# A change to a kernel

A Trainium2 kernel in raw Bass. Each change is traced through the code before it is run; then its result is given, and at the end why.

## The inputs

From the reference program:

~~~python
D_MODEL = 2048
BATCH = 1
SEQ = 256
DEPTH = 1
CHUNK = 64
Q_BLOCK = 128
FOX_HEADS = 8
FOX_HEAD_DIM = 128
FOX_WIDTH = FOX_HEADS * FOX_HEAD_DIM
HG_HEADS = 8
HG_KEY_DIM = 128
HG_VAL_DIM = 128
HG_KW = HG_HEADS * HG_KEY_DIM
HG_VW = HG_HEADS * HG_VAL_DIM
PEER_HEADS = 8
PEER_NKEYS = 128
PEER_EXPERTS = PEER_NKEYS * PEER_NKEYS
PEER_DKEY = 256
PEER_HALF = PEER_DKEY // 2
PEER_TOPK = 16
PEER_TOK_BLOCK = 128
EPS = 1e-6
SPLIT_SIZES = (FOX_WIDTH, FOX_WIDTH, FOX_WIDTH, FOX_HEADS,
               HG_KW, HG_KW, HG_VW, HG_VW,
               D_MODEL, D_MODEL)
N_IN = sum(SPLIT_SIZES)
kernel_name = "fox_hgrn2_peer_gated_hybrid"
_drawn_inputs = setup_inputs
def setup_inputs(seed: int = 0) -> dict:
    key = jax.random.key(seed)
    ks = jax.random.split(key, 16)
    f32 = jnp.float32
    nrm = lambda k, shape, s: (jax.random.normal(k, shape, f32) * s)
    return {
        "x": nrm(ks[0], (BATCH, SEQ, D_MODEL), 1.0),
        "norm1_g": 1.0 + nrm(ks[1], (DEPTH, D_MODEL), 0.02),
        "w_in": nrm(ks[2], (DEPTH, D_MODEL, N_IN), D_MODEL ** -0.5),
        "fox_f_bias": 2.0 + nrm(ks[3], (DEPTH, FOX_HEADS), 0.1),
        "hg_lb_logits": nrm(ks[4], (DEPTH + 1, HG_KW), 0.1),
        "hg_norm_g": 1.0 + nrm(ks[5], (DEPTH, HG_VW), 0.02),
        "w_a_up": nrm(ks[6], (DEPTH, FOX_WIDTH, D_MODEL), FOX_WIDTH ** -0.5),
        "w_b_up": nrm(ks[7], (DEPTH, HG_VW, D_MODEL), HG_VW ** -0.5),
        "w_o": nrm(ks[8], (DEPTH, D_MODEL, D_MODEL), D_MODEL ** -0.5),
        "norm2_g": 1.0 + nrm(ks[9], (DEPTH, D_MODEL), 0.02),
        "peer_wq": nrm(ks[10], (DEPTH, D_MODEL, PEER_HEADS * PEER_DKEY), D_MODEL ** -0.5),
        "peer_keys": nrm(ks[11], (DEPTH, PEER_HEADS, 2, PEER_NKEYS, PEER_HALF), PEER_HALF ** -0.5),
        "peer_u": nrm(ks[12], (DEPTH, PEER_EXPERTS, D_MODEL), D_MODEL ** -0.5),
        "peer_v": nrm(ks[13], (DEPTH, PEER_EXPERTS, D_MODEL), (PEER_HEADS * PEER_TOPK) ** -0.5),
        "norm_f_g": 1.0 + nrm(ks[14], (D_MODEL,), 0.02),
    }
def setup_inputs(seed=0):
    import zlib
    import numpy as np
    out = dict(_drawn_inputs(seed))
    spreads = {}
    factors = {'norm1_g': 4.518,
     'fox_f_bias': 3.882,
     'hg_lb_logits': 8.0,
     'hg_norm_g': 21.357,
     'norm2_g': 64.0,
     'norm_f_g': 7.763}
    for name, (base, spread) in spreads.items():
        noise = np.random.default_rng([zlib.crc32(name.encode()), seed]).standard_normal(out[name].shape)
        drawn = base * np.exp(spread * noise) if base else spread * noise
        out[name] = __import__('jax').numpy.asarray(drawn.astype(out[name].dtype))
    for name, factor in factors.items():
        out[name] = (out[name] * factor).astype(out[name].dtype)
    return out
~~~

## The kernel

This version passes the check below. Parts that the changes do not touch are left out, as marked.

~~~python
import numpy as np
import concourse.bass as bass
from concourse import mybir
from contextlib import ExitStack
P = 128
S = 256
NT = S // P
D = 2048
KD = D // P
H = 8
HW = H * P
GW = 512
# ... lines 13 to 15 left out
TOPK = 16
NSEL = H * TOPK
# ... lines 18 to 22 left out
COL_GB = COL_GA + D
G_HQF, G_HIG, G_FQK, G_FV, G_GA, G_AUP, G_GB, G_WO, G_WQ, G_END = 0, 4, 8, 12, 14, 18, 22, 30, 34, 38
UK = 4
def units_of(g):
    narrow = G_AUP <= g < G_GB or (G_GB <= g < G_WO and (g - G_GB) % 2)
    return (HW if narrow else D) // P // UK
UNIT0 = [sum(units_of(i) for i in range(g)) for g in range(G_END + 1)]
LEVELS = 8
MASKED = LEVELS - 1
SLOTS = 8
# ... lines 33 to 38 stand in the diff
VHALF = (slice(0, 768), slice(768, DW))
VPIECES = (((0, 512), (512, 768)), ((768, 1024), (1024, DW)))
BLOCKS = P
BATCHES = P // SC
CRING = 5
RAWS = 3
PIECES = 4
SPREAD_FROM, SPREAD_TWICE = 35, 57
IJ_GROUP = 45
# ... lines 48 to 62 left out
    uses += [(f"score{n}", n % 2) for n in range(4)]
    return uses
USES = scratch_uses()
def half_of(name):
    return dict(USES)[name]
def use_number(name):
    half, count = half_of(name), 0
    for other, h in USES:
        count += h == half
# ... lines 72 to 78 stand in the diff
    return range(min(BATCHES, first), min(BATCHES, first + (g >= SPREAD_FROM) + (g >= SPREAD_TWICE)))
def parts(g):
    first = 3 + g + (g + 3) // 4
    return range(min(56, first), min(56, first + 1 + (g % 4 == 0)))
def maker(n):
    return "dve" if n % PLACES == 7 else "act" if n % PLACES == 3 else "pool"
def halves(a, size):
    blocks = a.rearrange("p (n u h) -> p n u h", u=2, h=size // 2)
    return blocks[:, :, 0, :], blocks[:, :, 1, :]
class Chain:
    def __init__(self, engine, sem):
        self.engine, self.sem, self.n, self.turn = engine, sem, 0, 0
    def link(self, instruction):
        self.n += 1
        instruction.then_inc(self.sem, 1)
        self.engine.wait_ge(self.sem, self.n + self.turn)
# ... lines 95 to 99 left out
def build(nc, x, norm1_g, w_in, fox_f_bias, hg_lb_logits, hg_norm_g, w_a_up, w_b_up, w_o, norm2_g,
# ... lines 101 to 112 left out
    u_rows = peer_u.rearrange("l e d -> (l e) d")
    ctx = ExitStack()
    with ctx:
        def sb(name, shape, dt=fp32):
            return ctx.enter_context(nc.sbuf_tensor(name, shape, dt))
        def sem(name):
            return ctx.enter_context(nc.semaphore(name))
        ident = sb("ident", [P, P])
        fox_mask = sb("fox_mask", [P, S])
# ... lines 122 to 131 left out
        gsum = sb("gsum", [P, 2, H])
        KB = 256
        arena_at = (nc.sbuf_base + 31) // 32 * 32
        sb("arena", [P, 202 * KB])
        def at(name, kib, shape, dt=fp32):
            return nc.alloc_sbuf_tensor_at(name, [P, *shape], dt, offset=arena_at + int(kib * 1024))
        X = at("X", 0, [NT, D])
        hT_hi = at("hT_hi", 16, [KD, S], f32r)
        hT_lo = at("hT_lo", 32, [KD, S], f32r)
# ... lines 141 to 147 stand in the diff
        N1 = at("N1", 112, [NT, D])
        ob_hi = at("ob_hi", 112, [H, S], f32r)
        ob_lo = at("ob_lo", 120, [H, S], f32r)
        Z2 = at("Z2", 128, [16 * S])
        h2T_lo = at("h2T_lo", 128, [KD, S], f32r)
        ya_hi = at("ya_hi", 128, [H, S], f32r)
        ya_lo = at("ya_lo", 136, [H, S], f32r)
        V1 = at("V1", 144, [NT * HW])
        T1 = at("T1", 152, [16 * S])
        T2 = at("T2", 168, [16 * S])
        A2 = at("A2", 184, [3 * HW])
        masks = at("masks", 196, [LEVELS, P])
        weight_of1 = at("weight_of1", 32, [P, P])
        weight_of = [[at(f"weight_of0_{q}", kib, [P // PIECES, P]) for q, kib in enumerate((16, 128, 144, 168))],
                     [weight_of1[:, q * P // PIECES:(q + 1) * P // PIECES, :] for q in range(PIECES)]]
        v_raw = [at(f"v_raw{n}", kib, [DW]) for n, kib in enumerate((112, 117.5, 105))]
        v_hi, v_lo = at("v_hi", 184, [2, DW], f32r), at("v_lo", 160, [DW], f32r)
        e_hi, e_lo = at("e_hi", 97, [2, NT, 2 * P], f32r), at("e_lo", 101, [2, NT, 2 * P], f32r)
        gain_f = at("gain_f", 16, [D])
        starts = [at(f"starts{n}", kib, [CW]) for n, kib in enumerate((123, 125.5, 195, 197.5, 165.5))]
        ff_room = at("ff_room", 200, [2 * KB])
        room = [0]
        def carve(name, *shape, dt=fp32):
            lo, room[0] = room[0], room[0] + int(np.prod(shape)) * 4
            assert room[0] <= 16 * 1024
            return nc.alloc_sbuf_tensor_at(name, [P, *shape], dt, offset=arena_at + 96 * 1024 + lo)
        weight, gate, hid = carve("weight", NT, NSEL), carve("gate", NSEL), carve("hid", 4, NSEL)
        ijT, gateT = carve("ijT", NT, 2, P), carve("gateT", NT, P)
        hot_a, hot_b = carve("hot_a", 2, SC, P), carve("hot_b", 2, SC, P)
        hot_a1 = [at(f"hot_a1_{n}", kib, [SC, P]) for n, kib in enumerate((160, 162, 164, 166, 184, 188, 190, 192))]
        spot = [0]
        def spare(name, *shape, dt=fp32):
            lo, spot[0] = spot[0], spot[0] + int(np.prod(shape)) * 4
            assert spot[0] <= 12 * 1024
            return nc.alloc_sbuf_tensor_at(name, [P, *shape], dt, offset=arena_at + 184 * 1024 + lo)
        topv, topf, topi = spare("topv", 16, TOPK), spare("topf", 16, TOPK), spare("topi", 16, TOPK, dt=u32)
        best = spare("best", NT, NSEL)
        expert = at("expert", 200, [NT, NSEL], u32)
        bpos, bposf, rest = spare("bpos", 3, NSEL, dt=u32), spare("bposf", 3, NSEL), spare("rest", 2 * P)
        ij = spare("ij", NT, 2, NSEL)
        q_hg, k_hg = Z1[:, 0:8 * S], Z1[:, 8 * S:16 * S]
        o_hg = Z1[:, 0:8 * S].rearrange("p (t f) -> p t f", t=NT)
        hg_v, hg_gate = N1[:, :, 0:HW], N1[:, :, HW:D]
        fqT = Z2[:, 0:8 * S].rearrange("p (h s) -> p h s", h=H)
        fkT = Z2[:, 8 * S:16 * S].rearrange("p (h s) -> p h s", h=H)
        pqT = T2[:, D:2 * D].rearrange("p (a u s) -> p a u s", a=2, s=S)
# ... lines 194 to 197 left out
        gain1 = T1[:, 0:D]
# ... lines 199 to 203 left out
        gain2 = T1[:, 0:D]
        cand, hot = at("cand", 196, [2 * S]), at("hot", 198, [2 * S])
# ... lines 206 to 212 left out
        acc = ctx.enter_context(nc.psum_tensor("acc", [P, 2, 2 * GW], fp32))
# ... lines 214 to 217 left out
        unit_done, group_done = sem("unit_done"), sem("group_done")
# ... lines 219 to 223 left out
        r_ready, h2_ready = sem("r_ready"), sem("h2_ready")
# ... lines 225 to 232 left out
        ff_in, ff_abs, ff_exp = sem("ff_in"), sem("ff_abs"), sem("ff_exp")
        ff_log, c_ready, attn_ready, q_scaled = sem("ff_log"), sem("c_ready"), sem("attn_ready"), sem("q_scaled")
        fv_ready, gain_free, hg_gain_in = sem("fv_ready"), sem("gain_free"), sem("hg_gain_in")
        o_ready, ob_ready, ob_hi_ready, ob_split = sem("o_ready"), sem("ob_ready"), sem("ob_hi_ready"), sem("ob_split")
        logit_ready, exp_ready, p_ready = sem("logit_ready"), sem("exp_ready"), sem("p_ready")
        pT_ready, ya_in, ya_hi_ready, ya_split = sem("pT_ready"), sem("ya_in"), sem("ya_hi_ready"), sem("ya_split")
        ga_ready, gb_ready, gb_used = sem("ga_ready"), sem("gb_ready"), sem("gb_used")
        merged_hi, merged_split = sem("merged_hi"), sem("merged_split")
        keys_in, gain2_in, gain_f_in, keys_copied, q_copied = sem("keys_in"), sem("gain2_in"), sem("gain_f_in"), sem("keys_copied"), sem("q_copied")
# ... lines 242 to 249 stand in the diff
        a_dist, a_ready, b_hot_ready, hot_used, scattered = (
            sem("a_dist"), [sem("a_ready0"), sem("a_ready1_pool"), sem("a_ready1_dve"), sem("a_ready1_act")], sem("b_hot_ready"), sem("hot_used"), sem("scattered"))
        start_landed = [sem(f"start_landed{j}") for j in range(CRING)]
        x_added = sem("x_added")
        v_landed = [sem(f"v_landed{j}") for j in range(RAWS)]
        e_hi_ready, e_ready, v_hi_ready, v_ready, v_used = (
            sem("e_hi_ready"), sem("e_ready"), sem("v_hi_ready"), sem("v_ready"), sem("v_used"))
        y_summed, y_ready, out_done = sem("y_summed"), sem("y_ready"), sem("out_done")
        block = ctx.enter_context(nc.Block())
        @block.sync
        def _(sp):
# ... lines 261 to 290 left out
            load_loop(G_WQ, 4, wq_d, 0)
# ... lines 292 to 303 left out
            for n in range(2 * NT):
                t, cols = n // 2, slice(n % 2 * D // 2, (n % 2 + 1) * D // 2)
# ... lines 306 to 309 left out
        def _(pool):
# ... lines 311 to 314 left out
            steps.link(g.memset(fox_mask[:, :], 0.0))
            g.affine_select(out=ident[:, :], in_=ident[:, :], compare_op=ALU.not_equal, fill=1.0, base=0,
                            pattern=[[-1, P]], channel_multiplier=1).then_inc(consts_ready, 1)
            steps.link(g.affine_select(out=fox_mask[:, P:S], in_=fox_mask[:, P:S], compare_op=ALU.is_ge,
# ... lines 319 to 350 left out
                else:
                    last = g.tensor_copy(e_up, b_up)
                last.then_inc(diff_ready, 1)
            pool.wait_ge(gain_free, 1)
            pool.dma_start(hg_gain, hg_norm_g.partition_broadcast(P).rearrange("q l f -> q (l f)")
                           ).then_inc(hg_gain_in, 16)
            pool.wait_ge(ya_split, 2)
            pool.dma_start(keys_sb, keys_d).then_inc(keys_in, 16)
# ... lines 359 to 384 stand in the diff
                if maker(n) == "pool":
                    pool.wait_ge(hot_used, 2 + BATCHES + n - PLACES + 1)
                    pool.sem_inc(granted, 1)
                    for c in range(SC):
                        last = g.tensor_scalar(hot_a1[n % PLACES][:, c, :], iota_p, ijT[:, 1, 0, n * SC + c:n * SC + c + 1],
                                               None, ALU.is_equal)
                    last.then_inc(a_ready[1], 1)
            pool.wait_ge(h_used, 2)
            for s in range(NT * NSEL):
                if s == NSEL:
# ... lines 395 to 402 left out
                pool.indirect_dma_start(starts[s % CRING][:, :], None, v_gather[:, :],
                                        bass.IndirectOffsetOnAxis(ap=expert[:, s // NSEL, s % NSEL:s % NSEL + 1], axis=0)
                                        ).then_inc(start_landed[s % CRING], 16)
        @block.scalar
        def _(act):
            a = nc.scalar
            def hi(g, m, i=0, per=0):
# ... lines 410 to 413 left out
                a.activation(w_hi[:, m % 2, :, :], raw[:, m % 2, :, :], ACT.Copy).then_inc(hi_ready, 1)
# ... lines 415 to 418 left out
            a.activation(N1[:, 1, :], X[:, 1, :], ACT.Square, accum_out=stat[:, 0, 1:2]).then_inc(squared, 1)
# ... lines 420 to 422 left out
            def split_hi(name, to, ready):
                half = half_of(name)
                act.wait_ge(scr_ready[half], use_number(name))
                a.activation(to, scr[:, half, :].rearrange("p (k s) -> p k s", k=to.shape[1]),
                             ACT.Copy).then_inc(ready, 1)
# ... lines 428 to 434 left out
            a.activation(wff_hi[:, :, :], wff[:, :, :], ACT.Copy).then_inc(wff_hi_ready, 1)
# ... lines 436 to 481 left out
            def exps(pair):
                for n in range(4 * pair, 4 * pair + 4):
# ... lines 484 to 487 left out
                    a.activation(p, p, ACT.Exp, bias=fstat[:, 0, n:n + 1],
                                 accum_out=fstat[:, 1, n:n + 1]).then_inc(exp_ready, 1)
            def gate_a(n):
                act.wait_ge(group_done, G_GA + n + 1)
                a.activation(T1[:, n * 2 * GW:(n + 1) * 2 * GW], acc[:, n % 2, :], ACT.Sigmoid).then_inc(ga_ready, 1)
# ... lines 493 to 502 left out
            def hi_ya(n):
                act.wait_ge(ya_in, n + 1)
                a.activation(ya_hi[:, 4 * n:4 * n + 4, :], yaT[:, 4 * n:4 * n + 4, :], ACT.Copy).then_inc(ya_hi_ready, 1)
# ... lines 506 to 518 left out
            for n, t in enumerate((1, 0)):
                split_hi(f"ob{t}", ob_hi[:, :, t * P:(t + 1) * P], ob_hi_ready)
            hi(G_GB, 3)
            for n in range(4):
# ... lines 523 to 525 left out
                act.wait_ge(group_done, G_GB + 2 * n + 1)
                act.wait_ge(gb_used, 1 + n)
                a.activation(T2[:, 0:2 * GW], acc[:, 0, :], ACT.Sigmoid).then_inc(gb_ready, 1)
                act.wait_ge(gb_ready, n + 1)
                act.sem_inc(acc_free[0], 1)
            def hi_merged(n):
                act.wait_ge(gb_used, 2 + n)
                a.activation(hT_hi[:, 4 * n:4 * n + 4, :], merged[:, 4 * n:4 * n + 4, :], ACT.Copy
# ... lines 534 to 542 left out
            def square_x(n):
                act.wait_ge(normed, 4 + n + 1)
                for t in range(NT):
                    done = 1 + NT * n + t
                    act.wait_ge(squared, done)
                    a.activation(squares[:, done % 4, :], X[:, t, n * GW:(n + 1) * GW], ACT.Square,
                                 accum_out=stat[:, 5, 4 * t + n:4 * t + n + 1]).then_inc(squared, 1)
# ... lines 550 to 558 left out
            hi(G_WQ, 3)
            act.wait_ge(mean_ready, 3)
            a.activation(stat[:, 2, 0:NT], stat[:, 1, 0:NT], ACT.Sqrt).then_inc(root_ready, 1)
            hi(G_WQ + 1, 0)
            hi(G_WQ + 1, 1)
            act.wait_ge(r_ready, 1)
            for t in range(NT):
                a.activation(N1[:, t, :], N1[:, t, :], ACT.Copy, scale=stat[:, 3, t:t + 1]).then_inc(h2_ready, 1)
            hi(G_WQ + 1, 2)
            hi(G_WQ + 1, 3)
            with act.Fori(0, 2) as i:
                for m in range(4):
                    hi(G_WQ + 2, m, i, 4)
            def rows_to_psum(t):
                act.wait_ge(h2_ready, NT)
# ... lines 574 to 590 stand in the diff
                act.wait_ge(tanh_in, t + 1)
                a.activation(hid[:, 2, :], hid[:, 2, :], ACT.Tanh).then_inc(tanh_ready, 1)
            def scatter_out(t, n):
                act.wait_ge(hot_used, 2 + t * BATCHES + n + 1)
                src = scr[:, n % 2, SC * P:2 * SC * P].rearrange("p (s a) -> p s a", a=P)
                tokens = slice(n * SC, (n + 1) * SC)
                if t:
                    a.activation(weight_of1[:, :, tokens].rearrange("p a s -> p s a"), src, ACT.Copy
                                 ).then_inc(scattered, 1)
                    return
                for q in range(PIECES):
                    w = P // PIECES
                    to = weight_of[t][q][:, :, tokens].rearrange("p a s -> p s a")
                    last = a.activation(to, src[:, :, q * w:(q + 1) * w], ACT.Copy)
# ... lines 605 to 611 left out
                for c in range(SC):
                    last = a.activation(to[:, c, :], iota_p, ACT.Abs, scale=-1.0,
                                        bias=ijT[:, t, 0, n * SC + c:n * SC + c + 1])
                last.then_inc(a_dist, 1)
                made[0] += 1
                act.wait_ge(a_dist, made[0])
                a.activation(to, to, ACT.Relu, scale=-1.0, bias=1.0).then_inc(a_ready[3 if t else 0], 1)
            made = [0]
            rows_to_psum(0)
# ... lines 621 to 627 stand in the diff
                    act.wait_ge(ij_ready, 1)
                    hot_first(0, 0)
                for n in spread(i):
                    if n + 1 < BATCHES:
                        hot_first(0, n + 1)
                    scatter_out(0, n)
                if i == AHEAD_FROM:
                    act.wait_ge(ij_ready, 2)
                if AHEAD_FROM <= i < AHEAD_FROM + PLACES:
# ... lines 637 to 643 left out
            def high_e(pair):
# ... lines 645 to 647 left out
                for t in range(NT):
                    last = a.activation(e_hi[:, pair % 2, t, :],
                                        weight_of[t][q][:, at0:at0 + 2, :].rearrange("p a s -> p (a s)"), ACT.Copy)
                last.then_inc(e_hi_ready, 1)
            high_e(0)
            for n in range(BLOCKS):
# ... lines 654 to 656 left out
                a.activation(v_hi[:, n % 2, :], v_raw[n % RAWS][:, :], ACT.Copy).then_inc(v_hi_ready, 1)
                if n % 2 and n + 1 < BLOCKS:
                    high_e((n + 1) // 2)
            junk = weight_of[1][0][:, :, :].rearrange("p a s -> p (a s)")[:, 0:D]
            for n in range(NT):
                act.wait_ge(y_summed, n + 1)
                a.activation(junk, X[:, n, :], ACT.Square, accum_out=stat[:, 0, n:n + 1]).then_inc(squared, 1)
# ... lines 664 to 667 left out
        def _(dve):
# ... lines 669 to 675 left out
            def lo(g, m):
                dve.wait_ge(hi_ready, UNIT0[g] + m + 1)
                v.tensor_tensor(w_lo[:, m % 2, :, :], raw[:, m % 2, :, :], w_hi[:, m % 2, :, :].bitcast(fp32),
                                ALU.subtract).then_inc(lo_ready, 1)
# ... lines 680 to 682 left out
            def inverse_root(n, width, count):
                m, root, r, s = (stat[:, k, 0:n] for k in (1, 2, 3, 4))
                v.tensor_scalar(m, stat[:, 0, 0:n], 1.0 / width, EPS, ALU.mult, ALU.add).then_inc(mean_ready, 1)
                dve.wait_ge(root_ready, count)
                link(v.reciprocal(r, root))
                link(v.tensor_tensor(s, r, r, ALU.mult))
                link(v.tensor_tensor(s, s, m, ALU.mult))
                link(v.tensor_scalar(s, s, -0.5, 1.5, ALU.mult, ALU.add))
                link(v.tensor_tensor(r, r, s, ALU.mult))
# ... lines 692 to 704 left out
            link(v.scalar_tensor_tensor(out=N1[:, 0, :], in0=X[:, 0, :], scalar=1.0, in1=X[:, 0, :],
                                        op0=ALU.mult, op1=ALU.mult, accum_out=stat[:, 0, 0:1]))
            dve.wait_ge(squared, 1)
            inverse_root(NT, D, 1)
            dve.wait_ge(x_in[1], 16)
            dve.wait_ge(gain1_in, 16)
            for part in range(2):
                cols = slice(part * D // 2, (part + 1) * D // 2)
                for t in range(NT):
                    v.scalar_tensor_tensor(out=N1[:, t, cols], in0=X[:, t, cols], scalar=stat[:, 3, t:t + 1],
                                           in1=gain1[:, cols], op0=ALU.mult, op1=ALU.mult).then_inc(normed, 1)
# ... lines 716 to 725 left out
            link(v.tensor_tensor(lb[:, 2, :], lb[:, 0, :], lb[:, 1, :], ALU.add))
            link(v.reciprocal(lb[:, 2, :], lb[:, 2, :]))
            link(v.tensor_tensor(lb[:, 0, :], lb[:, 0, :], lb[:, 2, :], ALU.mult))
            link(v.tensor_scalar(lb[:, 1, :], lb[:, 0, :], -1.0, 1.0, ALU.mult, ALU.add))
            def copy_group(g, to):
                dve.wait_ge(group_done, g + 1)
                src = acc[:, g % 2, :]
# ... lines 733 to 740 left out
            def hig(n):
                copy_group(G_HIG + n, N1[:, :, n * GW:(n + 1) * GW])
# ... lines 743 to 767 left out
            for h in range(H):
                last = v.tensor_scalar(f[:, h * S:(h + 1) * S], k_hg[:, h * S:(h + 1) * S], lb[:, 1, h:h + 1],
                                       lb[:, 0, h:h + 1], ALU.mult, ALU.add)
# ... lines 771 to 775 left out
            v.tensor_scalar(k_hg, f, -1.0, 1.0, ALU.mult, ALU.add).then_inc(k_ready, 1)
# ... lines 777 to 779 left out
            link(v.tensor_tensor_scan(b_chunk, reset, b_tile, 0.0, ALU.mult, ALU.add))
# ... lines 781 to 784 left out
            v.tensor_tensor(bt[:, :, 1, :], bc[:, :, 1, :], bc[:, :, 0, CH - 1:CH].to_broadcast([P, 2 * H, CH]),
                            ALU.add).then_inc(b_ready, 1)
# ... lines 787 to 794 left out
            def times(lv):
# ... lines 796 to 798 left out
                v.tensor_tensor(e_lo, e_lo, k_lo, ALU.mult)
                v.tensor_tensor(e_up, e_up, q_up, ALU.mult).then_inc(level_ready, 1)
# ... lines 801 to 843 left out
            v.tensor_scalar(Z2[:, 0:8 * S], Z2[:, 0:8 * S], SCALE, None, ALU.mult).then_inc(q_scaled, 1)
            half = scratch("forget")
            v.tensor_scalar(ff[:, 0, :], scr[0:H, half, 0:S], ff_bias[:, 0:1], None, ALU.add).then_inc(ff_in, 1)
# ... lines 847 to 854 left out
            link(v.tensor_tensor_scan(ff[:, 1, :], ff[:, 0, :], ff[:, 2, :], 0.0, ALU.mult, ALU.add))
            v.tensor_scalar(neg_c, ff[:, 1, :], -1.0, None, ALU.mult).then_inc(c_ready, 1)
# ... lines 857 to 876 left out
            def shift(pair):
# ... lines 878 to 880 left out
                for b in range(2):
                    h = 2 * pair + b
                    src = scr[:, half, b * GW:b * GW + 384]
                    for t in range(NT):
                        n, at0, width = 2 * h + t, (0, P)[t], (t + 1) * P
                        link(v.scalar_tensor_tensor(out=prob[:, b, at0:at0 + width], in0=src[:, at0:at0 + width],
                                                    scalar=c_tok[:, t, h:h + 1], in1=fox_mask[:, S - width:S],
                                                    op0=ALU.add, op1=ALU.add))
# ... lines 889 to 891 left out
            def normalize(pair):
                for b in range(2):
# ... lines 894 to 896 left out
                    for t in range(NT):
                        n, at0, width = 2 * h + t, (0, P)[t], (t + 1) * P
                        last = v.tensor_scalar(prob[:, b, at0:at0 + width], prob[:, b, at0:at0 + width],
                                               fstat[:, 2, n:n + 1], None, ALU.mult)
# ... lines 901 to 946 left out
            def times_ya(n):
                dve.wait_ge(group_done, G_AUP + n + 1)
                dve.wait_ge(ga_ready, n + 1)
                part = T1[:, n * 2 * GW:(n + 1) * 2 * GW]
                v.tensor_tensor(part, part, acc[:, n % 2, :], ALU.mult).then_inc(acc_free[n % 2], 1)
# ... lines 952 to 954 left out
            link(v.tensor_tensor(sq, o_flat, o_flat, ALU.mult))
            lo(G_AUP + 1, 1)
            times_ya(0)
            link(v.tensor_reduce(stat[:, 0, :], sq.rearrange("p (u n) -> p u n", n=P), AX.X, ALU.add))
# ... lines 959 to 962 left out
            link(v.tensor_tensor(o_heads, o_heads, stat[:, 3, :].unsqueeze(2).to_broadcast([P, 16, P]), ALU.mult))
            lo(G_AUP + 3, 0)
            dve.wait_ge(hg_gain_in, 16)
            link(v.tensor_tensor(o_hg, o_hg, hg_gain.unsqueeze(1).to_broadcast([P, NT, HW]), ALU.mult))
# ... lines 967 to 969 left out
            v.tensor_tensor(o_hg, o_hg, hg_gate, ALU.mult).then_inc(ob_ready, 1)
# ... lines 971 to 974 left out
            for n, t in enumerate((1, 0)):
# ... lines 976 to 984 left out
            def add_yb(n):
                dve.wait_ge(group_done, G_GB + 2 * n + 2)
# ... lines 987 to 989 left out
                part = T1[:, n * 2 * GW:(n + 1) * 2 * GW]
                link(v.tensor_tensor(gated, T2[:, 0:2 * GW], acc[:, 1, :], ALU.mult))
                dve.sem_inc(acc_free[1], 1)
                v.tensor_tensor(part, part, gated, ALU.add).then_inc(gb_used, 1)
# ... lines 994 to 1019 left out
            def add_residual(n):
                dve.wait_ge(group_done, G_WO + n + 1)
                cols = slice(n * GW, (n + 1) * GW)
                part = X[:, :, cols]
                link(v.tensor_tensor(part, part, acc[:, n % 2, :].rearrange("p (t n) -> p t n", t=NT), ALU.add))
                dve.sem_inc(acc_free[n % 2], 1)
                dve.wait_ge(gain2_in, 16)
                v.tensor_tensor(N1[:, :, cols], part, gain2[:, cols].unsqueeze(1).to_broadcast([P, NT, GW]),
                                ALU.mult).then_inc(normed, 1)
# ... lines 1029 to 1036 left out
            lo(G_WQ, 0)
            lo(G_WQ, 1)
            add_residual(3)
            lo(G_WQ, 2)
            lo_h(3, True)
            lo(G_WQ, 3)
            dve.wait_ge(squared, 1 + 4 * NT)
            link(v.tensor_reduce(stat[:, 0, 0:NT], stat[:, 5, 0:4 * NT].rearrange("p (t n) -> p t n", t=NT),
                                 AX.X, ALU.add))
            inverse_root(NT, D, 3)
# ... lines 1047 to 1054 left out
            def top_keys(t, u):
                top16(topv[:, u, :], scores[t][:, u, :], topi[:, u, :])
            def select_part(t, pair, part):
                us, hs = slice(4 * pair, 4 * pair + 4), slice(2 * pair, 2 * pair + 2)
                ks = slice(2 * pair * TOPK, 2 * (pair + 1) * TOPK)
                tv = topv[:, us, :].rearrange("p (h c) k -> p h c k", c=2)
                tf = topf[:, us, :].rearrange("p (h c) k -> p h c k", c=2)
                if part < 4:
                    top_keys(t, 4 * pair + part)
                if part == 4:
                    link(v.tensor_copy(topf[:, us, :], topi[:, us, :]))
                    cands = cand.rearrange("p (h i j) -> p h i j", i=TOPK, j=TOPK)
                    link(v.tensor_tensor(cands, tv[:, :, 0, :].unsqueeze(3).to_broadcast([P, 2, TOPK, TOPK]),
                                         tv[:, :, 1, :].unsqueeze(2).to_broadcast([P, 2, TOPK, TOPK]), ALU.add))
                if part in (4, 5):
                    h = part - 4
                    kh = slice((2 * pair + h) * TOPK, (2 * pair + h + 1) * TOPK)
                    top16(best[:, t, kh], cand[:, h * S:(h + 1) * S], bpos[:, 0, kh])
                if part == 6:
                    v.tensor_scalar(bpos[:, 1, ks], bpos[:, 0, ks], 4, None, ALU.logical_shift_right)
                    link(v.tensor_scalar(bpos[:, 2, ks], bpos[:, 0, ks], TOPK - 1, None, ALU.bitwise_and))
                    link(v.tensor_copy(bposf[:, 0:2, ks], bpos[:, 1:3, ks]))
                if part in (6, 7):
                    c = part - 6
                    hots = hot.rearrange("p (m i) -> p m i", i=TOPK)
                    hot4 = hot.rearrange("p (h m i) -> p h m i", m=TOPK, i=TOPK)
                    link(v.tensor_tensor(hots, bposf[:, c, ks].unsqueeze(2).to_broadcast([P, 2 * TOPK, TOPK]),
                                         iota16[:, :].unsqueeze(1).to_broadcast([P, 2 * TOPK, TOPK]), ALU.is_equal))
                    link(v.tensor_tensor(hot4, hot4, tf[:, :, c, :].unsqueeze(2).to_broadcast([P, 2, TOPK, TOPK]),
                                         ALU.mult))
                    link(v.tensor_reduce(ij[:, t, c, ks], hots, AX.X, ALU.add))
                if part == 7:
                    link(v.scalar_tensor_tensor(out=bposf[:, 2, ks], in0=ij[:, t, 0, ks], scalar=float(P),
                                                in1=ij[:, t, 1, ks], op0=ALU.mult, op1=ALU.add))
                    v.tensor_copy(expert[:, t, ks], bposf[:, 2, ks]).then_inc(expert_ready, 1)
            def later_part(n):
                pairs = n // 8 + 1
                select_part(pairs // 4, pairs % 4, n % 8)
            def copy_q(n):
                copy_group(G_WQ + n, T2[:, D + n % 2 * 2 * GW:D + (n % 2 + 1) * 2 * GW])
                copied(G_WQ + n)
                dve.sem_inc(q_copied, 1)
            def copy_scores(n):
                half = scratch(f"score{n}")
                for t in range(NT):
                    link(v.tensor_scalar(scores[t][:, 4 * n:4 * n + 4, :],
# ... lines 1101 to 1120 stand in the diff
            copy_scores(3)
            later_part(2)
            def hot_second(t, n):
                dve.wait_ge(hot_used, t * BATCHES + 1 + n)
                for c in range(SC):
                    token = slice(n * SC + c, n * SC + c + 1)
                    last = v.tensor_scalar(hot_b[:, n % 2, c, :], iota_p, ijT[:, t, 1, token], gateT[:, t, token],
                                           ALU.is_equal, ALU.mult)
                last.then_inc(b_hot_ready, 1)
            def hot_first(n):
                dve.wait_ge(hot_used, 2 + BATCHES + n - PLACES + 1)
# ... lines 1132 to 1150 stand in the diff
                dve.wait_ge(gate_exp, t + 1)
                link(v.tensor_reduce(gsum[:, 0, :], g3, AX.X, ALU.add))
                link(v.reciprocal(gsum[:, 1, :], gsum[:, 0, :]))
                link(v.tensor_tensor(g3, g3, gsum[:, 1, :].unsqueeze(2).to_broadcast([P, H, TOPK]), ALU.mult))
                z, w = hid[:, t, :], hid[:, 2, :]
                link(v.tensor_tensor(w, z, z, ALU.mult))
                link(v.tensor_scalar(w, w, TANH_A * TANH_B, TANH_A, ALU.mult, ALU.add))
                v.tensor_tensor(w, w, z, ALU.mult).then_inc(tanh_in, 1)
                dve.wait_ge(tanh_ready, t + 1)
                link(v.scalar_tensor_tensor(out=hid[:, 3, :], in0=w, scalar=1.0, in1=z, op0=ALU.add, op1=ALU.mult))
                v.scalar_tensor_tensor(out=weight[:, t, :], in0=hid[:, 3, :], scalar=0.5, in1=gate[:, :],
                                       op0=ALU.mult, op1=ALU.mult).then_inc(weight_ready, 1)
                dve.wait_ge(weight_ready, t + 1)
            def copy_ij(t):
                dve.wait_ge(ij_landed, t + 1)
                v.tensor_copy(ijT[:, t, :, :], scr[:, 0, 0:2 * P].rearrange("p (c s) -> p c s", c=2)
                              ).then_inc(ij_ready, 1)
                dve.wait_ge(ij_ready, t + 1)
            def copy_gate(t):
# ... lines 1170 to 1179 stand in the diff
                            later_part(n)
                if i == GROUPS // 2 - 1:
                    copy_ij(0)
                if i == GROUPS // 2 + 1:
                    weights(0)
                    dve.sem_inc(h_used, 1)
                if i == GROUPS // 2 + 2:
                    copy_gate(0)
                if i == IJ_GROUP:
# ... lines 1189 to 1206 left out
            def add_start(s):
                t, k = s // NSEL, s % NSEL
# ... lines 1209 to 1211 left out
                v.scalar_tensor_tensor(out=X[:, t, 0:CW], in0=starts[s % CRING][:, :], scalar=weight[:, t, k:k + 1],
                                       in1=X[:, t, 0:CW], op0=ALU.mult, op1=ALU.add).then_inc(x_added, 1)
            low_e(0)
            for n in range(BLOCKS):
                dve.wait_ge(v_hi_ready, n + 1)
                for c, cols in enumerate(VHALF):
# ... lines 1218 to 1224 left out
            dve.wait_ge(x_added, NT * NSEL)
            y = [acc[:, :, :].rearrange("p a n -> p (a n)"), scr[:, :, :].rearrange("p a n -> p (a n)")]
            dve.wait_ge(v_used, 2 * BLOCKS)
            for t in range(NT):
                v.tensor_tensor(X[:, t, CW:D], y[t][:, 0:DW], X[:, t, CW:D], ALU.add).then_inc(y_summed, 1)
            dve.wait_ge(squared, 1 + 4 * NT + NT)
            inverse_root(NT, D, 4)
            dve.wait_ge(gain_f_in, 16)
            for n in range(2 * NT):
                t, cols = n // 2, slice(n % 2 * D // 2, (n % 2 + 1) * D // 2)
                v.scalar_tensor_tensor(out=X[:, t, cols], in0=X[:, t, cols], scalar=stat[:, 3, t:t + 1],
                                       in1=gain_f[:, cols], op0=ALU.mult, op1=ALU.mult).then_inc(y_ready, 1)
        @block.tensor
        def _(pe):
# ... lines 1239 to 1245 left out
            def transposed_unit(g, m, src, i=0, per=0):
# ... lines 1247 to 1251 left out
                for k in range(UK):
                    kk = m * UK + k
                    for f in range(FB):
                        to, cols = acc[:, g % 2, f * S:(f + 1) * S], slice(f * P, (f + 1) * P)
# ... lines 1256 to 1262 left out
            def natural_unit(g, m, src, i=0, per=0):
# ... lines 1264 to 1268 left out
                for k in range(UK):
                    kk = m * UK + k
                    for t in range(NT):
                        to, cols = acc[:, g % 2, t * GW:(t + 1) * GW], slice(t * P, (t + 1) * P)
# ... lines 1273 to 1277 left out
            def finish(g, i=0, per=0):
                pe.wait_ge(unit_done, UNIT0[g + 1] + i * per)
                pe.sem_inc(group_done, 1)
# ... lines 1281 to 1289 left out
            def transpose_norm(name, n):
                half = enter(name)
                for k in range(4):
                    for t in range(NT):
                        at0 = k * S + t * P
                        last = t_.transpose(scr[:, half, at0:at0 + P],
                                            N1[:, t, (4 * n + k) * P:(4 * n + k + 1) * P], ident[:, :])
# ... lines 1297 to 1445 left out
            for g in range(G_WO + 1, G_WQ):
# ... lines 1447 to 1460 left out
                                         start=True, stop=True)
                done(f"score{n}", last)
            for n in range(4):
                g = G_WQ + n
                for m in range(4):
                    if n == 0:
                        pe.wait_ge(h_ready, 4 + m + 1)
                    transposed_unit(g, m, (h2T_hi, h2T_lo))
# ... lines 1469 to 1475 stand in the diff
            def turn_ij(t):
                if t:
                    pe.wait_ge(ij_ready, t)
                pe.wait_ge(expert_ready, 4 * t + 4)
                for c in range(2):
                    last = t_.transpose(scr[:, 0, c * P:(c + 1) * P], ij[:, t, c, :], ident[:, :])
                last.then_inc(ij_landed, 1)
            def turn_gate(t):
                pe.wait_ge(weight_ready, t + 1)
                t_.transpose(scr[:, 1, 0:P], weight[:, t, :], ident[:, :]).then_inc(gate_landed, 1)
            def scatter(t, n):
# ... lines 1487 to 1491 left out
                else:
                    by = maker(n)
                    earlier = sum(maker(m) == by for m in range(PLACES, n + 1))
# ... lines 1495 to 1513 left out
            for n in range(BLOCKS):
                pe.wait_ge(e_ready, n // 2 + 1)
                e_cols = slice(n % 2 * P, (n % 2 + 1) * P)
                for c in range(2):
                    pe.wait_ge(v_ready, 2 * n + c + 1)
                    for t in range(NT):
                        flat = (acc, scr)[t][:, :, :].rearrange("p a n -> p (a n)")
# ... lines 1521 to 1531 left out
def kernel(**inputs):
# ... lines 1533 to 1539 left out
    laid["v_dense"] = peer_v[:, CW:D].reshape(P, P, DW).transpose(1, 0, 2)
# ... lines 1541 to 1545 left out
    args.append(nc.dram_tensor("out_0", (1, S, D), mybir.dt.float32, kind="ExternalOutput").ap())
    build(nc, *args)
    return run(nc, [arrays], core_ids=[0]).results[0]["out_0"]
~~~

## The check

Each version is built for the chip and then run in the instruction-level simulator with its race detector on. The run must end, and the outputs must be finite and agree with the reference within bounds. A version can fail by a data race, a semaphore race, a deadlock, NaN or inf, wrong values, a read of memory that it has not written, or a refusal by the build. The simulator fills memory that was never written with NaN and refuses most reads of bytes that still belong to an earlier tile.

## Change 1, to the kernel above

~~~diff
--- before.py
+++ after.py
@@ -33,6 +33,8 @@
 GATHERS = NT * NSEL
 FOUR = 4
 GROUPS = GATHERS // FOUR
+ROW_AT = (24, 152, 32, 40, 48, 56, 64, 72, 80, 88)
+LAST_TEN = 124
 SC = 4
 CW = 640
 DW = D - CW
@@ -72,7 +74,15 @@
         if other == name:
             return count
 def on_pool(q):
-    return q % FOUR == FOUR - 1 and q != GATHERS - 1
+    return q % FOUR == FOUR - 1 and FOUR <= q < GATHERS - 1
+def buffer_of(q):
+    if q < FOUR:
+        return q
+    if q < LAST_TEN:
+        return (q - FOUR) % len(ROW_AT)
+    return 2 + (q - LAST_TEN) % SLOTS
+def uses_before(q, j):
+    return sum(buffer_of(p) == j for p in range(q))
 def spread(g):
     twice = 2 * max(0, g - SPREAD_TWICE)
     first = max(0, min(g, SPREAD_TWICE) - SPREAD_FROM) + twice
@@ -141,7 +151,7 @@
         raw = at("raw", 48, [2, UK, GW])
         w_hi = at("w_hi", 64, [2, UK, GW], f32r)
         w_lo = at("w_lo", 80, [2, UK, GW], f32r)
-        slots = at("slots", 32, [SLOTS, D])
+        slots = [at(f"slots{j}", kib, [D]) for j, kib in enumerate(ROW_AT)]
         scores = [at("scores0", 16, [16, P]), at("scores1", 160, [16, P])]
         Z1 = at("Z1", 96, [16 * S])
         h2T_hi = at("h2T_hi", 96, [KD, S], f32r)
@@ -242,8 +252,8 @@
         h_used = sem("h_used")
         shifted, gate_exp, expert_ready = sem("shifted"), sem("gate_exp"), sem("expert_ready")
         granted, granted_w = sem("granted"), sem("granted_w")
-        row_landed = [sem(f"row_landed{j}") for j in range(SLOTS)]
-        row_used = [sem(f"row_used{j}") for j in range(SLOTS)]
+        row_landed = [sem(f"row_landed{j}") for j in range(len(ROW_AT))]
+        row_used = [sem(f"row_used{j}") for j in range(len(ROW_AT))]
         h2_rows, product_ready = sem("h2_rows"), sem("product_ready")
         tanh_in, tanh_ready, weight_ready = sem("tanh_in"), sem("tanh_ready"), sem("weight_ready")
         ij_landed, ij_ready, gate_landed, gateT_ready = sem("ij_landed"), sem("ij_ready"), sem("gate_landed"), sem("gateT_ready")
@@ -359,26 +369,28 @@
             pool.wait_ge(merged_split, 4)
             pool.dma_start(gain2, norm2_g.partition_broadcast(P).rearrange("q l f -> q (l f)")).then_inc(gain2_in, 16)
             def gather(q):
-                t, k, j = q // NSEL, q % NSEL, q % SLOTS
+                t, k, j = q // NSEL, q % NSEL, buffer_of(q)
                 if k % (2 * TOPK) == 0:
                     pool.wait_ge(expert_ready, q // (2 * TOPK) + 1)
-                if q == 2:
+                if q == 0:
+                    pool.wait_ge(group_done, G_WQ)
+                if q == 2 * FOUR:
                     pool.wait_ge(group_done, G_END)
-                if q >= SLOTS:
-                    pool.wait_ge(row_used[j], q // SLOTS)
+                if uses_before(q, j):
+                    pool.wait_ge(row_used[j], uses_before(q, j))
                 pool.sem_inc(granted, 1)
-                pool.indirect_dma_start(slots[:, j, :], None, u_rows,
+                pool.indirect_dma_start(slots[j][:, :], None, u_rows,
                                         bass.IndirectOffsetOnAxis(ap=expert[:, t, k:k + 1], axis=0)
                                         ).then_inc(row_landed[j], 16)
             def product(q):
-                j = q % SLOTS
-                pool.wait_ge(row_landed[j], 16 * (q // SLOTS + 1))
-                g.tensor_tensor(slots[:, j, :], slots[:, j, :], N1[:, q // NSEL, :], ALU.mult).then_inc(product_ready, 1)
+                j = buffer_of(q)
+                pool.wait_ge(row_landed[j], 16 * (uses_before(q, j) + 1))
+                g.tensor_tensor(slots[j][:, :], slots[j][:, :], N1[:, q // NSEL, :], ALU.mult).then_inc(product_ready, 1)
             pool.wait_ge(h2_ready, NT)
             for n in range(GROUPS):
                 for q in range(FOUR * n, FOUR * n + FOUR):
                     gather(q)
-                if n:
+                if on_pool(FOUR * n - 1):
                     product(FOUR * n - 1)
             pool.wait_ge(ij_ready, 2)
             for n in range(PLACES, BATCHES):
@@ -574,17 +586,17 @@
                 if t:
                     for q in range(NSEL - SLOTS, NSEL):
                         if not on_pool(q):
-                            act.wait_ge(row_used[q % SLOTS], q // SLOTS + 1)
+                            act.wait_ge(row_used[buffer_of(q)], uses_before(q + 1, buffer_of(q)))
                 for half in range(2):
                     if t == 0:
                         act.wait_ge(acc_free[half], 1 + G_END // 2)
                     a.activation(acc[:, half, :], N1[:, t, half * 2 * GW:(half + 1) * 2 * GW], ACT.Copy
                                  ).then_inc(h2_rows, 1)
             def sum_product(q):
-                act.wait_ge(product_ready, q // FOUR + 1)
-                row = slots[:, q % SLOTS, :]
+                act.wait_ge(product_ready, sum(map(on_pool, range(q + 1))))
+                row = slots[buffer_of(q)][:, :]
                 a.activation(row, row, ACT.Copy, accum_out=hid[:, q // NSEL, q % NSEL:q % NSEL + 1]
-                             ).then_inc(row_used[q % SLOTS], 1)
+                             ).then_inc(row_used[buffer_of(q)], 1)
             def weight_curves(t):
                 act.wait_ge(shifted, t + 1)
                 a.activation(gate[:, :], gate[:, :], ACT.Exp).then_inc(gate_exp, 1)
@@ -621,7 +633,7 @@
             for i in range(GROUPS):
                 if i == GROUPS // 2 - 1:
                     rows_to_psum(1)
-                if i < GROUPS - 1:
+                if on_pool(FOUR * i + FOUR - 1):
                     sum_product(FOUR * i + FOUR - 1)
                 if i == GROUPS // 2 + 1:
                     weight_curves(0)
@@ -1101,20 +1113,47 @@
                                          scr[:, half, t * GW:(t + 1) * GW].rearrange("p (u n) -> p u n", n=P),
                                          stat[:, 3, t:t + 1], None, ALU.mult))
                 dve.sem_inc(scr_free[half], 1)
-            for n in range(1, 4):
-                lo(G_WQ + n, 0)
-                lo(G_WQ + n, 1)
-                copy_q(n - 1)
-                lo(G_WQ + n, 2)
-                copy_scores(n - 1)
-                if n < 3:
-                    top_keys(0, 2 * n - 2)
-                lo(G_WQ + n, 3)
-                if n < 3:
-                    top_keys(0, 2 * n - 1)
-                else:
-                    for part in range(4, 8):
-                        select_part(0, 0, part)
+            def dot(q):
+                t, k, j = q // NSEL, q % NSEL, buffer_of(q)
+                row = N1[:, t, :]
+                if q >= FOUR and k >= 2:
+                    dve.wait_ge(h2_rows, 2 * t + 2)
+                    row = acc[:, :, :].rearrange("p a n -> p (a n)")
+                dve.wait_ge(row_landed[j], 16 * (uses_before(q, j) + 1))
+                v.scalar_tensor_tensor(out=slots[j][:, :], in0=slots[j][:, :], scalar=1.0, in1=row,
+                                       op0=ALU.mult, op1=ALU.mult, accum_out=hid[:, t, k:k + 1]
+                                       ).then_inc(row_used[j], 1)
+            lo(G_WQ + 1, 0)
+            copy_q(0)
+            lo(G_WQ + 1, 1)
+            copy_scores(0)
+            select_part(0, 0, 0)
+            lo(G_WQ + 1, 2)
+            select_part(0, 0, 1)
+            select_part(0, 0, 2)
+            lo(G_WQ + 1, 3)
+            select_part(0, 0, 3)
+            select_part(0, 0, 4)
+            lo(G_WQ + 2, 0)
+            select_part(0, 0, 5)
+            lo(G_WQ + 2, 1)
+            copy_q(1)
+            select_part(0, 0, 6)
+            lo(G_WQ + 2, 2)
+            select_part(0, 0, 7)
+            copy_scores(1)
+            lo(G_WQ + 2, 3)
+            dve.wait_ge(h2_ready, NT)
+            lo(G_WQ + 3, 0)
+            dot(0)
+            lo(G_WQ + 3, 1)
+            copy_q(2)
+            dot(1)
+            lo(G_WQ + 3, 2)
+            copy_scores(2)
+            dot(2)
+            lo(G_WQ + 3, 3)
+            dot(3)
             copy_q(3)
             later_part(0)
             later_part(1)
@@ -1132,19 +1171,9 @@
                 v.tensor_tensor(hot_a1[n % PLACES][:, :, :], iota_p.unsqueeze(1).to_broadcast([P, SC, P]),
                                 ijT[:, 1, 0, n * SC:(n + 1) * SC].unsqueeze(2).to_broadcast([P, SC, P]),
                                 ALU.is_equal).then_inc(a_ready[2], 1)
-            def dot(q):
-                t, k, j = q // NSEL, q % NSEL, q % SLOTS
-                row = N1[:, t, :]
-                if k >= 2:
-                    dve.wait_ge(h2_rows, 2 * t + 2)
-                    row = acc[:, :, :].rearrange("p a n -> p (a n)")
-                dve.wait_ge(row_landed[j], 16 * (q // SLOTS + 1))
-                v.scalar_tensor_tensor(out=slots[:, j, :], in0=slots[:, j, :], scalar=1.0, in1=row,
-                                       op0=ALU.mult, op1=ALU.mult, accum_out=hid[:, t, k:k + 1]
-                                       ).then_inc(row_used[j], 1)
             def weights(t):
-                for j in range(SLOTS):
-                    dve.wait_ge(row_used[j], (t + 1) * NSEL // SLOTS)
+                for j in range(len(ROW_AT)):
+                    dve.wait_ge(row_used[j], uses_before((t + 1) * NSEL, j))
                 g3 = gate[:, :].rearrange("p (h k) -> p h k", h=H)
                 b3 = best[:, t, :].rearrange("p (h k) -> p h k", h=H)
                 v.tensor_tensor(g3, b3, b3[:, :, 0:1].to_broadcast([P, H, TOPK]), ALU.subtract).then_inc(shifted, 1)
@@ -1170,10 +1199,9 @@
                 dve.wait_ge(gate_landed, t + 1)
                 v.tensor_copy(gateT[:, t, :], scr[:, 1, 0:P]).then_inc(gateT_ready, 1)
                 dve.wait_ge(gateT_ready, t + 1)
-            dve.wait_ge(h2_ready, NT)
             for i in range(GROUPS):
                 for q in range(FOUR * i, FOUR * i + FOUR):
-                    if not on_pool(q):
+                    if q >= FOUR and not on_pool(q):
                         dot(q)
                     if q % FOUR == 1:
                         for n in parts(i):
@@ -1469,7 +1497,7 @@
                     if n == 0 and m == 1:
                         pe.wait_ge(normed, 8)
                         transpose_norm("h23", 3)
-                    if n and m == 1:
+                    if n and m == (n > 1):
                         score(n - 1)
                 finish(g)
             score(3)
~~~

### Trace

**Step 1. Hunks in order.**
- Constants: ten row buffers at KiB 24, 152, 32, 40, ..., 88, and `LAST_TEN = 124`.
- `on_pool` now excludes q < 4. `buffer_of` and `uses_before` are new.
- `slots` becomes a list of ten [P, 2048] fp32 tensors, 8 KiB each.
- `row_landed` and `row_used` grow to ten semaphores each.
- `gather` starts at group_done G_WQ and waits for G_END only at q = 8. `product` uses the new indices.
- ACT: `rows_to_psum(1)` and `sum_product` use the new indices and counts.
- DVE: `dot` is defined earlier. The WQ interleaving is rewritten, with dot(0) to dot(3) inside group G_WQ+3.
- DVE: `weights` waits per buffer. The main loop skips dots with q < 4, and its wait on h2_ready moves up.
- PE: `score(0)` moves to m = 0 of n = 1.

**Step 2. Buffer map and counts.** q = 0..3 take buffers 0..3. q = 4 takes 0, q = 13 takes 9, q = 14 takes 0. q = 114 and 115 are the last uses of buffers 0 and 1, and q = 123 takes 9. q = 124 takes 2, 127 takes 5, 128 takes 6, 131 takes 9, 132 takes 2. For q = 4, `uses_before` is 1, so the gather waits for row_used[0] = 1, given by dot(0). Each new gather into j waits for all earlier uses of j, so increments from ACT and DVE on one row_used[j] come one at a time, and a threshold has only one meaning. Likewise only one DMA at a time is in flight per row_landed[j]. This suspicion closes on `pool.wait_ge(row_used[j], uses_before(q, j))`.

**Step 3. Pool and ACT counts.** `on_pool(-1)` and `on_pool(3)` are false; q = 7 is the first true one. Its product is issued at n = 2 and waited for as product_ready ≥ 1. q = 123 gives 30. The last, q = 255, is false on both sides. Is there a cycle at the changeover? gather(127) needs buffer 5, last used by q = 119, whose product was issued at n = 30. gather(131) needs buffer 9, used by q = 123, whose product was issued at n = 31. Neither depends on a later Pool instruction, so no cycle forms.

**Step 4. Do the new buffers collide with `weight_of`?** weight_of0_0 covers 16 to 32 KiB and weight_of0_2 covers 144 to 160, so they contain buffers 0 (24 to 32) and 1 (152 to 160). `scatter_out(0, n)` begins at group 35, that is q ≥ 140. Buffers 0 and 1 end at q = 115, and `weights(0)` at group 33 waits for every row_used[j]. `hot_first(0, 0)` and the scatters need gateT, which comes after that. The overlap is closed in time.

**Step 5. Old contents of the first four buffers.** Buffer 0 is the upper half of hT_hi, and 2 and 3 are hT_lo. Their last readers are the WO matmuls, closed by `pool.wait_ge(group_done, G_WQ)`. Buffer 1 is gain2. Its last read is in add_residual(3), which increments normed. ACT's square waits for normed, and DVE waits for `squared, 1 + 4 * NT` before the selection that gives expert_ready 1. That is ordered. The places of keys_sb and its transposed copy are left out, so nothing is claimed about them. Buffers 4 and up lie over raw, w_hi and w_lo and wait for G_END at q = 8; q = 4..7 reuse buffers 0..3.

**Step 6. PE and DVE order in WQ.** PE does unit (G_WQ+1, 0), then score(0), which presumably needs q_copied 1. DVE does lo(G_WQ+1, 0), then copy_q(0), so both are supplied. copy_scores(0) follows lo(G_WQ+1, 1). For n = 2, score(1) follows unit 1; DVE has given lo(.., 0), lo(.., 1) and copy_q(1) before waiting in copy_scores(1). For n = 3, lo 0, lo 1 and copy_q(2) precede copy_scores(2). There is no cycle here. dot(0) waits for a row whose gather needs h2_ready, expert_ready 1 and group_done G_WQ, all given earlier. select_part(0, 0, 0..3) reads u = 0..3, which copy_scores(0) filled.

**Step 7. What else does an early dot write?** Besides its slot, it writes `accum_out=hid[:, t, k:k + 1]`. hid comes from `carve`, whose base is `arena_at + 96 * 1024`. weight takes 2 × 128 × 4 = 1024 bytes and gate takes 512, so hid starts 1536 bytes past 96 KiB. But `h2T_hi = at("h2T_hi", 96, [KD, S], f32r)` covers 96 to 112 KiB. hid[:, 0, 0] is element 384 of each row, which is h2T_hi[:, 1, 128]. dot(0) to dot(3) write h2T_hi[:, 1, 128..131].

Is h2T_hi still live? PE runs `transposed_unit(g, m, (h2T_hi, h2T_lo))` for all four WQ groups, with `kk = m * UK + k`. Unit 0 of G_WQ+3 reads kk = 0..3, which includes block 1.

**Step 8. Is there an order between them?** DVE issues lo(G_WQ+3, 0), then dot(0). Unit 0 of G_WQ+3 cannot start before that lo is ready. dot(0) waits only for row_landed[0] = 16 (the row was requested after select part 7 of the previous group) and, earlier, for h2_ready. Neither follows from the completion of unit 0. The early dots with `q >= FOUR` false also skip the h2_rows wait. So DVE writes h2T_hi[:, 1, 128] while PE may be reading it, or before it does.

dot(1) follows lo(G_WQ+3, 1) and copy_q(2), and copy_q(2) waits only for the group before. It is equally unordered with unit 0. dot(2) follows lo(G_WQ+3, 2), which reuses w_lo half 0. If the left-out part of the unit handling waits for unit 0 there, dots 2 and 3 are safe, but dots 0 and 1 are not. Before the change the first dot came after copy_q(3), which waits for the last group, so the overlap was ordered then.

**Step 9. Consequence in values.** A read after the write would give, in each partition, a finite dot product in place of one transposed value of h2 for token 128, and the query of heads 6 and 7 would be wrong there. The output could then be off too. No NaN follows, and hid itself is not overwritten through h2T_hi, since h2T_hi was filled before.

**Step 10. Remaining places.** `rows_to_psum(1)` overwrites acc after waiting for the non-Pool rows of q = 120..127, with uses_before(q + 1, j); the earlier dots on the in-order DVE precede these. dot(128) and dot(129) read N1. `weights(t)` waits for the right totals per buffer. The dot's operands are all SBUF or one PSUM input, which is legal for the Vector engine.

**Step 11. Weighing.** The one fault found is the write of hid[:, 0, 0..1] over h2T_hi while unit 0 of the last WQ group reads it. No printed wait orders the pair on any schedule, so the race detector should report it before values are compared. Wrong values would rank second. The left-out lines could save it only by an unseen wait on unit 0 between lo(G_WQ+3, 0) and dot(0), and the printed code has none. The forecast is a data race between DVE and PE.

Verdict before the run: it fails with a data race (chance of passing: 5 in 100).

### Result

The version read memory that it had not written, or went out of bounds.

~~~text
RuntimeError: Attempt to read data for sbuf tensor h2T_hi_68 (id: 40) accessed memory that's potentially conflicting with
  - hid_102 (line 183, 
~~~

## Trying a fix

Steps 7 and 8 found this fault. The message names `h2T_hi_68` (id: 40) as the tensor read and `hid_102` as the conflict; 183, where the text is cut, is the `return` line of `carve`. The first four sums need another home until G_END.

~~~diff
--- before.py
+++ after.py
@@ -1122,5 +1122,6 @@
                 dve.wait_ge(row_landed[j], 16 * (uses_before(q, j) + 1))
                 v.scalar_tensor_tensor(out=slots[j][:, :], in0=slots[j][:, :], scalar=1.0, in1=row,
-                                       op0=ALU.mult, op1=ALU.mult, accum_out=hid[:, t, k:k + 1]
+                                       op0=ALU.mult, op1=ALU.mult,
+                                       accum_out=gsum[:, 0, q:q + 1] if q < FOUR else hid[:, t, k:k + 1]
                                        ).then_inc(row_used[j], 1)
             lo(G_WQ + 1, 0)
@@ -1156,4 +1157,7 @@
             dot(3)
             copy_q(3)
+            for j in range(FOUR):
+                dve.wait_ge(row_used[j], 1)
+            link(v.tensor_copy(hid[:, 0, 0:FOUR], gsum[:, 0, 0:FOUR]))
             later_part(0)
             later_part(1)
~~~

`gsum` stands outside the arena and its printed uses begin in `weights(0)`. The copy follows `copy_q(3)`, whose wait for `group_done` G_END puts it after every read of `h2T_hi`. Each `row_used` wait counts one early dot, and the next increment there needs a gather that waited for that dot. No space is added. Left over are unprinted tenants of buffer 1 at 152 KiB, and any unprinted uses of `gsum`. Chance of passing: 77 in 100.

The patched version passed the check.

The run confirms that nothing else in the change fails the check; the patched version was not run on a chip. The patch cures the fault: the four early dots keep their places and no longer write over `h2T_hi`. It gives up no overlap that the change set out to gain, and adds one small copy with four waits before `later_part(0)`. The pass also clears, for the simulator, the doubts about buffer 1 and `gsum`.

## Why change 1 failed

The rule that decides the case is in the check's description: the simulator "refuses most reads of bytes that still belong to an earlier tile". DVE's write made the bytes belong to `hid`, and a later read through `h2T_hi` was refused. The message, as far as it is printed, names no instruction; unit 0 of `G_WQ + 3` is the likely reader, since it reads block 1 of `h2T_hi`.

In the passing kernel the dots came after `copy_q(3)`, whose `dve.wait_ge(group_done, g + 1)` waits for the last group. A chip could be harmed: engines order themselves only by semaphores, so the matmul could take a dot product as part of token 128's row (not run).

The trace in hindsight. The bytes and the missing order were found in steps 7 and 8. The wrong step is 11: "the race detector should report it before values are compared". It assumed that an unordered pair is always reported as a race. Step 8 had already allowed that DVE writes "while PE may be reading it, or before it does", and the two accesses use different tensor names at one address. Step 11 ranked only a data race and wrong values, and never weighed the refusal rule in the check's text.

Step 4 names the overlap of buffers 0 and 1 with the `weight_of0` pieces but omits `weight_of1`, which at 32 KiB and 64 KiB long lies over buffers 2 to 9. This does no damage here, since its scatters follow the second half's weights. Step 4 is also wrong that `hot_first(0, 0)` needs gateT: its printed lines read only `iota_p`, `ijT` and `to` after `act.wait_ge(ij_ready, 1)`, and gateT enters through `hot_second`. The conclusion stands, because the scatters need `hot_b`, and `scatter_out` is what writes `weight_of0`.

To carry over. When an operation moves earlier in a kernel with hand-placed overlapping tensors, check its accumulator output as well as its main output against what is still read at that address. If the two accesses go through different tensor names, weigh the simulator's ownership refusal beside a race report.
